# A change to a kernel

A Trainium2 kernel in raw Bass. Each change is traced through the code before it is run; then its result is given, and at the end why.

## The inputs

From the reference program:

~~~python
D_MODEL = 2048
BATCH = 1
SEQ = 256
DEPTH = 1
HEAD_DIM = 128
N_ATTN_HEADS = 8
ATTN_WIDTH = N_ATTN_HEADS * HEAD_DIM
N_CONV_GROUPS = 8
CONV_CH = N_CONV_GROUPS * HEAD_DIM
MIX_WIDTH = ATTN_WIDTH + CONV_CH
IN_COLS = 3 * ATTN_WIDTH + 2 * CONV_CH
CONV_K = 31
MOBA_BLOCK = 256
MOBA_TOPK = 3
Q_CHUNK = 128
D_FF = -(-8 * D_MODEL // (3 * 256)) * 256
N_MOD = 6
RMS_EPS = 1e-6
LN_EPS = 1e-5
NEG_INF = -1e30
CHUNK = 64
N_META = 16
D_ATTN = D_MODEL // 2
ATTN_HEADS = D_ATTN // HEAD_DIM
POOL_WINDOWS = (2, 4, 8, 16)
N_POOL_GROUPS = len(POOL_WINDOWS)
D_POOL = D_MODEL // 2
POOL_GROUP_DIM = D_POOL // N_POOL_GROUPS
D_FF_2 = 11 * D_MODEL // 4
CONV_WIDTH = 3
Q_BLOCK = 128
EPS = 1e-6
SPLIT_SIZES = (D_ATTN, D_ATTN, D_ATTN, ATTN_HEADS, D_POOL, D_MODEL, D_MODEL)
SPLIT_IDX = tuple(int(i) for i in np.cumsum(SPLIT_SIZES)[:-1])
D_IN = sum(SPLIT_SIZES)
F_OFF = 3 * D_ATTN
_drawn_inputs = setup_inputs
def setup_inputs(seed=0):
    out = dict(first_inputs(seed))
    for name, value in second_inputs(seed + 1).items():
        if name != "x":
            out[name + "_2"] = value
    return out
def setup_inputs(seed=0):
    import zlib
    import numpy as np
    out = dict(_drawn_inputs(seed))
    spreads = {}
    factors = {'mix_pre_g': 7.378,
     'mix_post_g': 7.185,
     'conv_b': 4.908,
     'conv_ln_g': 7.377,
     'conv_ln_b': 8.0,
     'ffn_pre_g': 5.957,
     'ffn_post_g': 7.903,
     'mix_pre_g_2': 3.217,
     'mix_post_g_2': 11.642,
     'ffn_pre_g_2': 9.057,
     'ffn_conv_b_2': 21.383,
     'ffn_post_g_2': 65.15}
    for name, (base, spread) in spreads.items():
        noise = np.random.default_rng([zlib.crc32(name.encode()), seed]).standard_normal(out[name].shape)
        drawn = base * np.exp(spread * noise) if base else spread * noise
        out[name] = __import__('jax').numpy.asarray(drawn.astype(out[name].dtype))
    for name, factor in factors.items():
        out[name] = (out[name] * factor).astype(out[name].dtype)
    return out
~~~

## The kernel

This version passes the check below. Parts that the changes do not touch are left out, as marked.

~~~python
import numpy as np
import concourse.bass as bass
from concourse import mybir
from contextlib import ExitStack, contextmanager
D = 2048
KT = D // 128
SEQ, META = 256, 16
ALL = SEQ + META
LIVE0 = META - 2
LIVE = ALL - LIVE0
HD, HEADS = 128, 8
DA = HD * HEADS
# ... lines 13 to 18 left out
MODS = 6
# ... lines 20 to 22 left out
LEAD = 3
# ... lines 24 to 26 left out
QSUM = sum(QW)
# ... lines 28 to 35 left out
TURN_ORDER = ["x", "x", "x"] + ["y", "y", "x"] + ["y", "x"] * 4 + ["y", "y"]
SUM_COLS = ((2, 128), (2, 128), (3, LIVE // 3), (2, 128))
# ... lines 38 to 62 stand in the diff
GROUP_END = [max(n for n, (g, _) in enumerate(W_OUT_ORDER) if g == j) for j in range(8)]
SB, ST = slice(META, ALL), slice(LIVE0, ALL)
SF = slice(META, ALL + 2)
ROW = 320
class Count:
    def __init__(self, start=0):
        self.c, self.i, self.per, self.c0 = start, None, 0, 0
    def enter(self, i, per):
        self.i, self.per, self.c0 = i, per, self.c
    def leave(self, trips):
        assert self.c - self.c0 == self.per, (self.c - self.c0, self.per)
        self.c, self.i = self.c0 + self.per * trips, None
    def at(self, mult=1, add=0):
        base = self.c * mult + add
        return base if self.i is None or not self.per else self.i * (self.per * mult) + base
    def div(self, d, mult, add):
        base = (self.c // d) * mult + add
        if self.i is None or not self.per:
            return base
        assert self.per % d == 0
        return self.i * (self.per // d * mult) + base
    def mod(self, d):
        assert self.i is None or self.per % d == 0
        return self.c % d
    def next(self, n=1, mult=1, add=0):
        self.c += n
        return self.at(mult, add)
# ... lines 90 to 114 left out
    for c, _ in counts:
# ... lines 116 to 118 left out
def build(nc, tokens, params, conv_taps, f_bias, ada_first, ada_w, w_in, w_out, w_gate, w_up, w_down, w_in_2, w_f_2,
# ... lines 120 to 123 left out
    with ctx:
# ... lines 125 to 132 left out
        def place(name, reg, off, shape, dt=f32):
            n = 4
            for s in shape[1:]:
                n *= s
            spans = {"hhi": ("hhi", "hlo")}.get(reg, (reg,))
            assert off + n <= sum(sizes[r] for r in spans), name
            return nc.alloc_sbuf_tensor_at(name, shape, dt, offset=base + region[reg] + off, align_bytes=4)
        def rows(name, reg, off, n, dt=f32r):
# ... lines 141 to 144 left out
        def sem(name):
            return ctx.enter_context(nc.semaphore(name))
# ... lines 147 to 149 left out
        xt = place("xt", "xt", 0, [128, KT, ALL])
# ... lines 151 to 169 left out
        sm1 = place("sm1", "r2", 22784, [128, 128 + SEQ])
        v_t1 = place("v_t1", "r2", 24832, [128, 2, 128])
        p_t1 = place("p_t1", "r2", 25856, [128, 384])
        sq_pair = [place(f"sq_pair{n}", reg, off, [128, 2, 2, SUM_W[n]])
                   for n, (reg, off) in enumerate((("r1", 0), ("r2", 27200), ("r3", 4352), ("r2", 29248)))]
        sq_sum = [place(f"sq_sum{n}", reg, off, [128, 2, SUM_W[n]])
                  for n, (reg, off) in enumerate((("r1", 4096), ("r2", 31296), ("r3", 0), ("r2", 33344)))]
# ... lines 177 to 183 stand in the diff
        hid_lo_b = place("hid_lo_b", "r3", 4288, [128, 4, SEQ], f32r)
        tg = place("tg", "r2", 20992, [128, 4, LIVE])
        tu = place("tu", "r2", 25120, [128, 4, LIVE])
        us = place("us", "r2", 20992, [128, 8, LIVE])
        sigg = place("sigg", "r2", 192, [128, 2, SEQ])
        tap_sum = place("tap_sum", "hlo", 16576, [128, 4, SEQ])
        tap_part = [place(f"tap_part{n}", "r2", off, [128, 4, SEQ]) for n, off in enumerate((33792, 27392))]
# ... lines 191 to 200 left out
        sm = place("sm", "r2", 23936, [128, QSUM])
# ... lines 202 to 217 left out
        pcol = sb("pcol", [128, 7, 128])
        cwt = sb("cwt", [128, AT, CONV_K])
        ident = sb("ident", [128, 128])
        ones = sb("ones", [128, 128])
# ... lines 222 to 228 left out
        mod = sb("mod", [128, MODS, KT])
        cact = sb("cact", [128, KT])
        coef = sb("coef", [128, 4, KT])
        bf = sb("bf", [HEADS, 1])
        mx = sb("mx", [128, 3])
        rs = sb("rs", [128, 3])
        col = sb("col", [128, 2, 3])
        bank = ctx.enter_context(nc.psum_tensor("bank", [128, 8, 512], f32))
        B_S, B_N, B_P, B_V = 4, 5, 6, 7
        adab, ccol, pscale = pcol[:, 0, 0:96], pcol[:, 0, 96:112], pcol[:, 0, 112:120]
        g_mix1, g_mixp1, g_ffn1, g_ffnp1 = (pcol[:, 1, 16 * n:16 * n + 16] for n in range(4))
# ... lines 240 to 250 left out
        c_loaded, rows_loaded = sem("c_loaded"), sem("rows_loaded")
        consts = sem("consts")
        cact_ready = sem("cact_ready")
        pre_loaded = [sem(f"pre_loaded{n}") for n in range(4)]
# ... lines 255 to 261 stand in the diff
        row_copied = sem("row_copied")
        pair_squared, pair_added = sem("pair_squared"), sem("pair_added")
        ada_sum, acc_summed = sem("ada_sum"), sem("acc_summed")
        mod_ready = sem("mod_ready")
        coef_ready, coef_first = sem("coef_ready"), sem("coef_first")
# ... lines 267 to 294 left out
        soft = sem("soft")
        p_masked = sem("p_masked")
        v_copied, p_exp = sem("v_copied"), sem("p_exp")
        p_ready = sem("p_ready")
# ... lines 299 to 326 left out
        def _(sp):
# ... lines 328 to 345 left out
            sp.dma_start(pcol[:, 0, :], params[:, 0, :]).then_inc(c_loaded, 16)
            def pre(i):
                if i >= 4:
                    sp.wait_ge(pre_used if KINDS[i - 4] == "S" else tile_used, NTH[i - 4] + 1)
                sp.dma_start(ada_pre[:, i % 4], ada_first[i]).then_inc(pre_loaded[i % 4], 16)
            def opened(q, g):
                half(block(w_in, q, (N_A if g % 2 else N_G) + g // 2))
            for i in range(7):
                pre(i)
            opened(0, 0)
            pre(7)
# ... lines 357 to 368 stand in the diff
                nums = [sp.snap(i + n) for n in (N_Q, N_K, N_V)]
# ... lines 370 to 430 left out
        def _(gp):
            gp.memset(ident[:, :], 0.0).then_inc(consts, 1)
            gp.memset(ones[:, :], 1.0).then_inc(consts, 1)
# ... lines 434 to 443 left out
            def ada_load(a):
                slot, (part, kt) = ADA_SLOT[a], ADA_ROW[a]
                before = [b for b in range(a) if ADA_SLOT[b] == slot]
                if before and before[-1] in SUMMED:
                    gp.wait_ge(row_added, SUMMED.index(before[-1]) + 1)
                elif before:
                    gp.wait_ge(ada_used, TIMED.index(before[-1]) + 1)
# ... lines 451 to 467 left out
            gp.memset(y[:, :, SB], 0.0).then_inc(y_zero, 1)
# ... lines 469 to 490 left out
            gp.memset(y[:, :, SB], 0.0).then_inc(y_zero, 1)
        @block.scalar
        def _(act):
            halves, done, banks = Count(), Count(RING), Banks()
            def convert():
                if halves.i is None and halves.c >= HALVES:
                    return
                slot = halves.mod(RING)
                act.wait_ge(raw_loaded[slot], halves.div(RING, 16, 16))
                act.wait_ge(half_used, halves.at(1, 1))
                act.activation(w_hi[:, slot], raw[:, slot], ACT.Copy).then_inc(hi_ready, 1)
                halves.next()
# ... lines 503 to 513 left out
            act.dma_start(xt[:, :, :].rearrange("p t n -> p (t n)"), tokens).then_inc(rows_loaded, 16)
            act.dma_start(pcol[:, 1:7, :], params[:, 1:7, :]).then_inc(rows_loaded, 16)
            act.dma_start(cwt[:, :, :], conv_taps).then_inc(rows_loaded, 16)
            act.dma_start(bf[:, :], f_bias).then_inc(rows_loaded, 16)
            def quarters(b, n):
                return bank[:, b, 0:512 if n == 4 else 256].rearrange("p (a b) -> p a b", a=n)
            act.wait_ge(c_loaded, 16)
# ... lines 521 to 527 stand in the diff
                act.activation(stat[:, 0:width], bank[:, B_N, 0:width], ACT.Sqrt, scale=1.0 / n,
                               bias=eps[:, 0:1] if n == D else eps[:, 1:2]).then_inc(root_ready, 1)
            def col_sqrt(step):
                n, w = SUM_COLS[step]
                act.wait_ge(sum_ready, step + 1)
                act.activation(col[0:w, 0, 0:n], bank[0:w, B_N, 0:n], ACT.Sqrt, scale=1.0 / D, bias=eps[0:w, 0:1])\
                   .then_inc(col_root, 1)
            def pair_square(step, j, src, added=None):
# ... lines 536 to 539 left out
                act.activation(sq_pair[step][:, j % 2], src, ACT.Square).then_inc(pair_squared, 1)
# ... lines 541 to 544 left out
            def next_h(step, squared, cols, gain):
# ... lines 546 to 558 left out
                act.activation(stat[:, 0:width], bank[:, B_N, 0:width], ACT.Copy).then_inc(quads_copied, 1)
                root(width, (quads_total, step + 1))
            def h_tile(kt, cols, shift=None):
                act.wait_ge(term_ready, terms.next())
                if shift is None:
                    act.activation(h1_hi[:, kt, :], y[:, kt, cols], ACT.Copy).then_inc(h_hi_ready, 1)
# ... lines 565 to 567 left out
            def copy_rows(n, b):
                act.activation(rows_sb[:, n % 2], bank[:, b, :], ACT.Copy).then_inc(row_copied, 1)
            def copy_first(q):
                act.wait_ge(pre_used, 4 * q + 4)
                act.activation(rows_pre[:, :], bank[:, B_V, :], ACT.Copy).then_inc(row_copied, 1)
            def h_tiles(q, ks):
                act.wait_ge(pre_mod, q + 1)
# ... lines 575 to 584 stand in the diff
            convert()
            h_tiles(0, (3,))
            for q in (1, 2):
# ... lines 588 to 590 left out
                for _ in range(2):
                    convert()
# ... lines 593 to 606 stand in the diff
                    act.wait_ge(ag_up, n)
                act.activation(sigg[:, :, :], both(b), ACT.Sigmoid).then_inc(ag_sig, 1)
# ... lines 609 to 615 left out
            def tap_unit(u):
                g, k = u // ACT_TAPS, u % ACT_TAPS
                j = DVE_TAPS + 1 + k
                if k == 0 and g:
                    act.wait_ge(taps_added, ACT_TAPS * g)
                if k > 2:
                    act.wait_ge(taps_added, u - 2)
                for t in range(4):
                    dst = tap_part[k % 2] if k else tap_sum
                    act.activation(dst[:, t, :], upad[:, 4 * g + t, j:j + SEQ], ACT.Copy,
                                   scale=cwt[:, 4 * g + t, j:j + 1]).then_inc(taps_ready, 1)
            def conv_units(step):
                nonlocal units
                if step in CONV_BEGIN:
                    begin_conv(CONV_BEGIN[step])
                for _ in range(CONV_UNITS[step]):
                    tap_unit(units)
                    units += 1
            for g in range(OPEN):
                act.wait_ge(half_used, done.next())
                if g % 2 == 0:
# ... lines 637 to 643 stand in the diff
                    act.activation(dst, src, ACT.Copy).then_inc(v_copied, 1)
                act.wait_ge(p_masked, masked.next())
                for rows, o, w, j in tiles:
                    act.activation(sm[0:rows, o:o + w], sm[0:rows, o:o + w], ACT.Exp, bias=mx[0:rows, j:j + 1],
                                   accum_out=rs[0:rows, j:j + 1]).then_inc(p_exp, 1)
            def copy_pt(parts):
                act.wait_ge(pt_done, pts.next())
                for dst, src in parts:
                    act.activation(dst, src, ACT.Copy).then_inc(pt_copied, 1)
            def round_out(a_hi, head, width):
                act.wait_ge(o_done, outs.next())
                act.activation(a_hi[:, ds(head), 0:width], bank[:, B_P:B_P + 1, 0:width], ACT.Copy).then_inc(o_hi, 1)
            def attend(n, pair, sm, exp_tiles, v_parts, pt_parts, a_hi, width):
                if n == 4:
                    copy_pt(pt_parts)
                if n == 5:
                    round_out(a_hi, pair * 2, width)
# ... lines 661 to 671 stand in the diff
                    round_out(a_hi, pair * 2 + 1, width)
            attend1 = lambda n, pair: attend(n, pair, sm1, [(128, 0, 128, 0), (128, 128, SEQ, 1)],
                                             [(v_t1[:, :, :], quarters(B_V, 2))],
                                             [(p_t1[:, :], bank[:, B_P, 0:384])], a1_hi, SEQ)
            def heads1(pair, last=False):
                body = 0 if pair is None else pair + 1
                for n in range(12):
                    convert()
                    if last and n == 11:
                        act.activation(warm[:, :], eps[:, 0:1], ACT.Silu)
                    if pair is None and n == 10:
# ... lines 683 to 689 stand in the diff
                    conv_units(OPEN + 12 * body + n)
                    if n in (5, 8, 11):
                        g = n // 4 - 1 + n // 11
                        act.wait_ge(half_used, done.next(4))
                        act.activation(qkv1[:, g], both(g), ACT.Copy).then_inc(bank_free[g], 1)
                    if last and n == 8:
                        for g in range(2):
                            act.wait_ge(cen_ready, 4 * g + 4)
                            act.activation(ln_sq[:, g], cv[:, 4 * g:4 * g + 4, :], ACT.Square).then_inc(ln_squared, 1)
# ... lines 699 to 705 left out
            for n in range(32):
# ... lines 707 to 711 left out
                if n < 2:
                    for t in range(4 * n, 4 * n + 4):
                        act.wait_ge(ln_term, t + 1)
                        act.activation(cv[:, t, :], cv[:, t, :], ACT.Silu, bias=lnb[:, t:t + 1]).then_inc(ln_silu, 1)
# ... lines 716 to 722 stand in the diff
                    act.wait_ge(mod_ready, 2)
                    act.activation(h_hi[0][:, :, ALL:ALL + 1], mod[:, 3].rearrange("p (t a) -> p t a", a=1), ACT.Copy)\
# ... lines 725 to 740 left out
            for j in range(LATE[0], 8):
                scale_y(y1[:, 2 * j, SB], both(j % 3)[:, 0], 2 * j, coef[:, 1]).then_inc(late_scaled, 1)
                scale_y(y1[:, 2 * j + 1, SB], both(j % 3)[:, 1], 2 * j + 1, coef[:, 1]).then_inc(bank_free[j % 3], 1)
# ... lines 744 to 750 left out
            def hid_round(t, hi=hid_hi):
                for o in range(2):
                    act.wait_ge(hid_ready, hids.next())
                    act.activation(hi[:, t + o], hid[:, t + o], ACT.Copy).then_inc(hid_hi_ready, 1)
# ... lines 755 to 779 left out
            def up1(i, b, t, hi=hid_hi):
                for o in range(2):
                    act.wait_ge(bank_free[b + o], banks.read)
                    act.activation(hi[:, t + o], hid[:, t + o], ACT.Copy).then_inc(hid_hi_ready, 1)
            def tap(dst, slot, i, b, t, first):
                for o in range(2):
                    ch = i * 4 + (t + o + first)
                    act.wait_ge(bank_free[b + o], banks.read)
                    act.activation(dst[:, t + o:t + o + 1, :], us[:, slot + o:slot + o + 1, 0:SEQ], ACT.Identity,
                                   scale=pcol[:, 4, ds(ch)], bias=pcol[:, 3, ds(ch)]).then_inc(tap_ready, 1)
# ... lines 790 to 979 left out
            def out_scaled(b, tile):
                for o in range(2):
                    act.activation(y2[:, ds(tile + o), ST], bank[:, b + o:b + o + 1, 0:LIVE], ACT.Copy,
                                   scale=g_mixp2[:, ds(tile + o)]).then_inc(bank_free[b + o], 1)
# ... lines 984 to 994 left out
        def _(dve):
            halves, done, banks = Count(), Count(RING), Banks()
            def convert():
                if halves.i is None and halves.c >= HALVES:
                    return
                slot = halves.mod(RING)
                dve.wait_ge(hi_ready, halves.at(1, 1))
                dve.tensor_tensor(w_lo[:, slot], raw[:, slot], fp(w_hi[:, slot]), ALU.subtract).then_inc(lo_ready, 1)
                halves.next()
# ... lines 1004 to 1015 left out
            dve.memset(rs[:, :], 0.0).then_inc(half_used, RING)
# ... lines 1017 to 1025 left out
            def finish_first(q):
                dve.wait_ge(ada_sum, parts_done.next())
                dve.tensor_tensor(mod[:, 0, 4 * q:4 * q + 4], bank[:, B_V, 496:500], adab[:, 4 * q:4 * q + 4],
                                  ALU.add).then_inc(pre_mod, 1)
            def shift_term(kt):
                dve.scalar_tensor_tensor(out=y[:, ds(kt), SB], in0=xt[:, ds(kt), SB], scalar=coef[:, 0, ds(kt)],
                                         in1=rstd[:, 0:SEQ].rearrange("p (a n) -> p a n", a=1),
                                         op0=ALU.mult, op1=ALU.mult).then_inc(term_ready, 1)
# ... lines 1034 to 1055 left out
            def next_x(step, src, cols, h_cols=None, gain=None, late=()):
                width = cols.stop - cols.start
                def normed(p):
                    if p >= LATE[step]:
                        dve.wait_ge(*late[p - LATE[step]])
                    dve.tensor_tensor(src[:, 2 * p:2 * p + 2, cols], src[:, 2 * p:2 * p + 2, cols], two(bank[:, B_N], width),
                                      ALU.mult).then_inc(y_normed, 1)
# ... lines 1063 to 1068 left out
                for q in range(4):
# ... lines 1070 to 1074 left out
                    for p in pairs:
                        dve.wait_ge(y_normed, 8 * step + p + 1)
                        dve.tensor_tensor(xt[:, 2 * p:2 * p + 2, cols], xt[:, 2 * p:2 * p + 2, cols],
                                          src[:, 2 * p:2 * p + 2, cols], ALU.add).then_inc(x_ready, 1)
# ... lines 1079 to 1094 left out
            dve.wait_ge(rows_loaded, 64)
            def scale_tile(kt):
                i = [n for n in range(len(KINDS)) if KINDS[n] == "C"][kt]
                dve.wait_ge(pre_loaded[i % 4], 16 * (i // 4 + 1))
                dve.tensor_tensor_reduce(out=ada_pre[:, i % 4], in0=ada_pre[:, i % 4], in1=c_row[:, :], scale=1.0,
# ... lines 1100 to 1130 stand in the diff
            scale_tile(3)
            y_tile(3)
            h_low(3)
            for q in (1, 2):
# ... lines 1135 to 1146 left out
                finish_first(q)
                scale_tile(4 * q + 3)
                y_tile(4 * q + 3)
# ... lines 1150 to 1178 stand in the diff
                dve.wait_ge(conv_begun, 4 * g + n % 4 + 1)
                if n >= 4:
                    dve.wait_ge(conv_step, 1 + i - 3)
                dve.scalar_tensor_tensor(out=cv[:, t, :], in0=upad[:, t, j:j + SEQ], scalar=cwt[:, t, j:j + 1],
                                         in1=cv[:, t, :], op0=ALU.mult, op1=ALU.add).then_inc(conv_step, 1)
# ... lines 1184 to 1190 left out
            def conv_join(g):
                dve.wait_ge(taps_added, ACT_TAPS * g + ACT_TAPS - 1)
# ... lines 1193 to 1195 left out
            rows, slot_loads = Count(SUMMED_4), [Count() for _ in range(ADA_RING)]
            for a in range(3 * KT):
                slot_loads[ADA_SLOT[a]].next()
            summed = 0
            def early_row(first=False):
                nonlocal summed
                a = SUMMED[summed]
                slot, kt = ADA_SLOT[a], ADA_ROW[a][1]
                dve.wait_ge(ada_loaded[slot], 16 * (a // ADA_RING + 1))
# ... lines 1205 to 1210 stand in the diff
                                                  in1=acc[:, :], op0=ALU.mult, op1=ALU.add)
                op.then_inc(row_added, 1)
                summed += 1
            def ada_row(dst, slot, kt):
                dve.wait_ge(ada_loaded[slot], slot_loads[slot].next(1, 16))
                dve.wait_ge(row_added, rows.at())
                dve.scalar_tensor_tensor(out=dst[:, :], in0=ada_raw[:, slot], scalar=cact[:, ds(kt)],
                                         in1=dst[:, :], op0=ALU.mult, op1=ALU.add).then_inc(row_added, 1)
                rows.next()
# ... lines 1220 to 1243 left out
            scored, soft_n, exped, outs = (Count() for _ in range(4))
            def softmax_max(sm, parts, tiles, rows):
# ... lines 1246 to 1250 left out
                for o, w, src in parts:
                    dve.scalar_tensor_tensor(out=sm[0:rows, o:o + w], in0=src, scalar=SCALE, in1=bias[0:rows, o:o + w],
                                             op0=ALU.mult, op1=ALU.add).then_inc(soft, 1)
                dve.wait_ge(soft, soft_n.next(len(parts)))
                for o, w, j in tiles:
                    dve.reduce_max(mx[0:rows, j:j + 1], sm[0:rows, o:o + w], AX.X).then_inc(soft, 1)
                dve.wait_ge(soft, soft_n.next(len(tiles)))
                n = len(tiles)
                dve.tensor_scalar(mx[0:rows, 0:n], mx[0:rows, 0:n], -1.0, None, ALU.mult).then_inc(p_masked, 1)
            def softmax_norm(sm, tiles, rows):
                n = len(tiles)
# ... lines 1262 to 1268 stand in the diff
                dve.wait_ge(o_hi, outs.next())
                dve.tensor_tensor(a_lo[:, ds(head), 0:width], bank[:, B_P:B_P + 1, 0:width],
                                  fp(a_hi[:, ds(head), 0:width]), ALU.subtract).then_inc(o_lo, 1)
            def attend(n, pair, sm, parts, tiles, rows, a_hi, a_lo, width):
# ... lines 1273 to 1281 left out
            def fold(a, b):
                dve.tensor_tensor(ln_sum[:, :, :], a, b, ALU.add).then_inc(ln_added, 1)
                dve.wait_ge(ln_added, folds.next())
                dve.tensor_tensor(ln_sum[:, 0:2, :], ln_sum[:, 0:2, :], ln_sum[:, 2:4, :], ALU.add).then_inc(ln_added, 1)
                folds.next()
            for body in range(4):
                for n in range(12):
# ... lines 1289 to 1291 left out
                    if body and n not in (3, 7):
                        attend1(n, body - 1)
                    if body == 0 and n == 11:
                        dve.wait_ge(consts, 8)
                    if body == 1 and n == 2:
                        finish(2)
                        dve.wait_ge(mod_ready, 1)
# ... lines 1299 to 1304 stand in the diff
                        fold(cv[:, 0:4, :], cv[:, 4:8, :])
                    if body == 3 and n == 9:
                        dve.wait_ge(ln_squared, 2)
                        fold(ln_sq[:, 0], ln_sq[:, 1])
                    if body == 3 and n == 7:
                        dve.wait_ge(mu_sum, 1)
                        dve.tensor_scalar(stat[:, 0:SEQ], bank[:, B_N, 0:SEQ], 1.0 / DA, None, ALU.mult).then_inc(stat_ready, 1)
# ... lines 1312 to 1314 left out
                    if body == 3 and n == 11:
                        inverse(SEQ)
                        for t in range(AT):
                            dve.scalar_tensor_tensor(out=cv[:, t, :], in0=cv[:, t, :], scalar=lng[:, t:t + 1],
                                                     in1=rstd[:, 0:SEQ], op0=ALU.mult, op1=ALU.mult).then_inc(ln_term, 1)
                done.next(12)
            added = 0
            for n in range(32):
# ... lines 1323 to 1345 left out
                if n == 28:
# ... lines 1347 to 1349 left out
                    dve.scalar_tensor_tensor(out=coef[:, 2], in0=mod[:, 4], scalar=1.0, in1=g_ffn1,
                                             op0=ALU.add, op1=ALU.mult).then_inc(coef_ready, 1)
# ... lines 1352 to 1393 left out
            def first1():
# ... lines 1395 to 1399 left out
                def terms(q):
                    for kt in range(4 * q, 4 * q + 4):
                        dve.scalar_tensor_tensor(out=y[:, kt, SB], in0=xt[:, kt, SB], scalar=coef[:, 2, kt:kt + 1],
                                                 in1=rstd2[:, 0:SEQ], op0=ALU.mult, op1=ALU.mult).then_inc(term_ready, 1)
# ... lines 1404 to 1645 left out
            def mix(body):
# ... lines 1647 to 1651 left out
                for o in range(2):
                    dve.wait_ge(bank_free[b + o], banks.read)
                    dve.tensor_tensor(gp_s[:, o:o + 1], gp_s[:, o:o + 1], ga_s[:, o:o + 1], ALU.add).then_inc(m_ready, 1)
# ... lines 1655 to 1694 left out
            for m, (c, t) in enumerate(TURNS):
# ... lines 1696 to 1698 left out
                dve.scalar_tensor_tensor(out=part, in0=bank[:, m % 4, :], scalar=col[:, 1, t:t + 1], in1=part,
                                         op0=ALU.mult, op1=ALU.add).then_inc(out_ready, 1)
        @block.tensor
        def _(pe):
# ... lines 1703 to 1727 left out
            def quarter(q, x_hi, x_lo, cols, n_kt=KT, kt0=0, ready=None):
                if ready is not None:
                    pe.wait_ge(ready[0], ready[1] + 4 * q + 4)
                half(lambda kt: x_hi[:, kt, cols], lambda kt: x_lo[:, kt, cols],
                     range(kt0 + 4 * q, kt0 + 4 * q + 4), cols.stop - cols.start, q == 0, q == n_kt // 4 - 1)
            def ada_products(rows, slot, kt, b):
                for g in range(4):
                    mm = pe.matmul(bank[32 * g:32 * g + 32, b, :], cact[:, kt:kt + 1].to_broadcast([128, 32]),
                                   rows[:, slot, 512 * g:512 * g + 512], start=kt == 0, stop=kt == KT - 1)
                return mm
            def ada_row(n, b):
                a = TIMED[n]
                slot = ADA_SLOT[a]
                pe.wait_ge(ada_loaded[slot], 16 * (a // ADA_RING + 1))
                ada_products(ada_raw, slot, ADA_ROW[a][1], b).then_inc(ada_used, 1)
# ... lines 1743 to 1754 left out
            def piece(p):
                i, q, pc = [n for n in range(len(KINDS)) if KINDS[n] == "S"][p], p // 4, p % 4
                pe.wait_ge(pre_loaded[i % 4], 16 * (i // 4 + 1))
                if q and pc == 0:
                    pe.wait_ge(pre_mod, q)
                for r in range(4):
                    kt = 4 * pc + r
                    mm = pe.matmul(bank[32 * r:32 * r + 32, B_V, :],
                                   cact[:, kt:kt + 1].to_broadcast([128, 32]), ada_pre[:, i % 4, 512 * r:512 * r + 512],
                                   start=pc == 0, stop=pc == 3)
                mm.then_inc(pre_used, 1)
# ... lines 1766 to 1771 left out
            def opened(g, q):
                slot = halves.mod(RING)
                b = OPEN_BANK[g]
                pe.wait_ge(lo_ready, halves.at(1, RING + 1))
                for k in range(4):
                    kt = 4 * q + k
                    pe.wait_ge(h_ready, kt + 1)
                    for o in range(2):
                        wh = w_hi[:, slot, k, o * 128:o * 128 + 128]
                        wl = w_lo[:, slot, k, o * 128:o * 128 + 128]
                        dst, first, end = bank[:, b, 256 * o:256 * o + 256], kt == 0 and o == 0, kt == KT - 1
                        pe.matmul(dst, wh, h1_hi[:, kt, :], start=first, stop=False, skip_group_check=True)
                        pe.matmul(dst, wh, h1_lo[:, kt, :], start=False, stop=False, skip_group_check=True)
                        mm = pe.matmul(dst, wl, h1_hi[:, kt, :], start=False, stop=end, skip_group_check=True)
                mm.then_inc(half_used, 1)
                halves.next()
            for n in range(4):
                for k in range(4):
# ... lines 1790 to 1801 stand in the diff
            pe.wait_ge(root_ready, 1)
            for q in (1, 2):
                piece(4 * q)
                opened(0, q - 1)
                piece(4 * q + 1)
                opened(1, q - 1)
                opened(2, q - 1)
                piece(4 * q + 2)
                opened(3, q - 1)
                piece(4 * q + 3)
                opened(4, q - 1)
# ... lines 1813 to 1824 stand in the diff
            ada = 0
            for g in range(OPEN):
                if g == 2:
                    pe.wait_ge(ag_sig, 1)
                if g >= 2:
                    ada_row(ada, B_N)
# ... lines 1831 to 1841 left out
            def turn_p(n_tiles, parts):
                pe.wait_ge(p_ready, probs_n.next(n_tiles))
                for dst, src in parts:
                    rows = src.shape[0]
# ... lines 1846 to 1890 left out
            def sum_rows(n):
                pe.wait_ge(row_added, n)
                for g in range(4):
                    mm = pe.matmul(bank[32 * g:32 * g + 32, 3, :], ones[:, 0:32], acc[:, 512 * g:512 * g + 512],
                                   start=False, stop=True)
                mm.then_inc(acc_summed, 1)
            for body in range(4):
                v_ready = used[2]
                for n in range(12):
                    if body == 0 and n == 0:
                        pe.wait_ge(ag_sig, 3)
                    if body == 0 and n == 4:
                        pe.wait_ge(ag_up, 3)
                    if body == 0 and n == 8:
# ... lines 1905 to 1918 stand in the diff
                        pe.wait_ge(ln_added, 2 if n == 7 else 4)
                        for t in range(2):
                            mm = pe.matmul(bank[:, B_N, 0:SEQ], ones[:, :], ln_sum[:, t, :], start=t == 0, stop=t == 1)
# ... lines 1922 to 1978 left out
            def turn_x(m):
                if m >= 3:
                    pe.wait_ge(x_copied, m - 2)
                turn(X_BANKS[m % 3], xt, *TURNS[m]).then_inc(x_turned, 1)
# ... lines 1983 to 2159 left out
def first_parts(w):
    shift = w[:, :D].reshape(4, 4, 128, 4, 512).transpose(3, 0, 2, 1, 4).reshape(KT, 128, D)
    scale = w[:, D:2 * D].T.reshape(KT, 128, D)
# ... lines 2163 to 2202 left out
~~~

## The check

Each version is built for the chip and then run in the instruction-level simulator with its race detector on. The run must end, and the outputs must be finite and agree with the reference within bounds. A version can fail by a data race, a semaphore race, a deadlock, NaN or inf, wrong values, a read of memory that it has not written, or a refusal by the build. The simulator fills memory that was never written with NaN and refuses most reads of bytes that still belong to an earlier tile. The race detector takes semaphore waits and drains, with what follows from them, as order. Queue order serves between TensorE's matmuls and transposes, except in the row-tile case below; on another engine it does not order a compute instruction's write after an earlier compute instruction's read, whatever the distance. It also counts as data races, when nothing orders them, two engines on one PSUM bank and 32-partition quadrant, reads included; two matmuls from different row tiles of one tiling mode into one bank and quadrant; and two Pool instructions in which different Q7 cores both read or both write the same 16 partitions, the cores being counted from each operand's start partition. A wait on an engine's compute instruction covers its earlier compute instructions. Most reads of SBUF or PSUM bytes last written under another tensor's name are refused, padding included.

## Change 1, to the kernel above

~~~diff
--- before.py
+++ after.py
@@ -38,25 +38,26 @@
 ADA_ROW = [(part, a) for part in range(2, 6) for a in range(KT)]
 ADA_RING = 3
 ADA_SLOT = [a % 3 for a in range(3 * KT)] + [a % 2 for a in range(KT)]
-ADA_HEADS = (range(10), (0, 3, 6, 9), (0, 3, 6, 9), (7, 10))
-ADA_HEADS_ROWS = (1, 2, 2, 1)
+ADA_HEADS = (tuple(range(10)), (0, 0, 4, 4, 9, 9), (0, 0, 4, 4, 9, 9), (5, 7, 9, 11))
+ADA_HEADS_ADDED = ((), (2, 6), (2, 6), ())
 OPEN = 8
 OPEN_BANK = (5, 4, 2, 3, 0, 1, 6, 7)
-KINDS = "SSCSCSCC" * 3 + "SSSSCCCC"
+KINDS = "SCSCSSCC" + "SSCSCSCC" * 3
+LOADED = {1: (1,), 2: (2,), 3: (3, 4), 4: (5,), 5: (6,), 6: (7, 8), 7: (9,)}
 NTH = [KINDS[:i].count(KINDS[i]) for i in range(len(KINDS))]
 ADA_OUT = (5, 8)
-ADA_ADDED = (2, 4, 6, 8, 10, 12, 14, 16, 18, 20, 21, 22)
-SUMMED = [a for a in range(2 * KT + 2, 4 * KT) if a not in (2 * KT + 4, 2 * KT + 6)]
+ADA_ADDED = (6, 8, 10, 12, 14, 16, 18, 19, 20, 21)
+SUMMED = [a for a in range(4 * KT) if KT < a < 2 * KT and a % 8 in (2, 5) or a == 2 * KT + 5 or a >= 2 * KT + 7]
 TIMED = [a for a in range(4 * KT) if a not in SUMMED]
+SUMMED_3 = sum(a < 2 * KT for a in SUMMED)
 SUMMED_4 = sum(a < 3 * KT for a in SUMMED)
-ACT_TAPS = 20
+ACT_TAPS = 22
 DVE_TAPS = CONV_K - 1 - ACT_TAPS
 CONV_STEPS = 4 * DVE_TAPS + ACT_TAPS
-CONV_OPS = (0, 0, 0, 0, 1, 2, 3, 3, 3, 4, 3, 4, 3, 4, 3, 4, 3, 4, 2, 2, 3, 2, 2, 4, 2, 2, 3, 2,
-            2, 4, 2, 2, 3, 2, 2, 4, 2, 2, 3, 2, 2, 4, 2, 2, 3, 3, 2, 2, 2, 0, 0, 0, 0, 0, 0, 0)
-CONV_UNITS = (0, 0, 0, 0, 0, 2, 1, 1, 1, 1, 2, 1, 1, 1, 1, 1, 1, 1, 1, 1, 1, 0, 2, 0, 0, 2, 1, 1,
-              1, 1, 0, 1, 1, 1, 1, 0, 1, 1, 1, 0, 2, 0, 1, 1, 1, 1, 0, 1, 0, 0, 0, 0, 0, 0, 0, 0)
-SOFT_STEPS = 1 + 2 + 1
+CONV_OPS = (0, 0, 0, 0, 1, 2, 3, 3, 3, 3, 4, 3, 3, 3, 4, 3, 3, 3, 2, 2, 3, 2, 1, 3, 2, 1, 1, 3,
+            3, 3, 2, 2, 3, 2, 1, 3, 2, 1, 1, 3, 3, 3, 2, 2, 3, 2, 2, 2, 2, 0, 0, 0, 0, 0, 0, 0)
+CONV_UNITS = (0, 0, 0, 0, 2, 1, 1, 1, 1, 1, 1, 2, 1, 1, 2, 1, 1, 2, 0, 2, 0, 1, 1, 0, 2, 0, 1, 1,
+              1, 1, 1, 1, 1, 1, 1, 1, 0, 0, 2, 0, 2, 1, 1, 1, 1, 0, 1, 1, 0, 0, 0, 0, 0, 0, 0, 0)
 CONV_BEGIN = {4: 0, 22: 1}
 W_OUT_ORDER = [(j, 0) for j in range(3)] + [(j, q) for j in range(3) for q in (2, 3)] + [(j, 1) for j in range(3)] \
     + [(j, q) for j in range(3, 8) for q in range(4)]
@@ -177,7 +178,6 @@
         ln_sum = place("ln_sum", "r2", 33792, [128, 4, SEQ])
         ln_sq = place("ln_sq", "r1", 0, [128, 2, 4, SEQ])
         sq_four = place("sq_four", "r2", 4096, [128, 4, 4, SEQ])
-        sq_all = place("sq_all", "r2", 20480, [128, 4, SEQ])
         sq2 = place("sq2", "r3", 29856, [128, 2, LIVE])
         x_t = place("x_t", "r3", 8448, [128, 2, D])
         hid_hi_b = place("hid_hi_b", "r3", 192, [128, 4, SEQ], f32r)
@@ -255,7 +255,7 @@
         pre_used, tile_used = sem("pre_used"), sem("tile_used")
         c_spread, c_copied = sem("c_spread"), sem("c_copied")
         pre_mod = sem("pre_mod")
-        four_squared, four_added, four_summed = sem("four_squared"), sem("four_added"), sem("four_summed")
+        four_squared, four_summed = sem("four_squared"), sem("four_summed")
         ag_sig, ag_up = sem("ag_sig"), sem("ag_up")
         ada_loaded = [sem(f"ada_loaded{n}") for n in range(ADA_RING)]
         ada_used, row_added = sem("ada_used"), sem("row_added")
@@ -357,12 +357,13 @@
             for q in range(1, 4):
                 for n in range(8):
                     pre(8 * q + n)
-                    if 0 < n < 7:
+                    if q < 3 and 0 < n < 7:
                         opened(q - 1, n)
+                    if q == 3:
+                        for m in LOADED.get(n, ()):
+                            opened(max(m - 7, 0) if m > 6 else 2, min(m, 7))
                 if q < 3:
                     opened(q, 0)
-            for q in range(3):
-                opened(q, 7)
             for g in range(8):
                 opened(3, g)
             with loop(sp, 4, (halves, 12)) as i:
@@ -521,7 +522,6 @@
             act.activation(cact[:, :], ccol, ACT.Silu).then_inc(cact_ready, 1)
             act.wait_ge(consts, 5)
             act.activation(warm[:, :], eps[:, 0:1], ACT.Sqrt)
-            act.wait_ge(rows_loaded, 64)
             terms = Count()
             def root(width, ready, n=D):
                 act.wait_ge(*ready)
@@ -575,10 +575,11 @@
                 for k in ks:
                     h_tile(4 * q + k, SB, mod[:, 0])
             for n in range(4):
-                act.activation(sq_four[:, n], xt[:, 4 * n:4 * n + 4, SB], ACT.Square).then_inc(four_squared, 1)
-            for n in range(4):
                 act.wait_ge(c_spread, n + 1)
                 act.activation(c_row[:, 512 * n:512 * n + 512], bank[:, n, :], ACT.Copy).then_inc(c_copied, 1)
+            act.wait_ge(rows_loaded, 64)
+            for n in range(4):
+                act.activation(sq_four[:, n], xt[:, 4 * n:4 * n + 4, SB], ACT.Square).then_inc(four_squared, 1)
             root(SEQ, (four_summed, 1))
             copy_first(0)
             h_tiles(0, (0, 1, 2))
@@ -593,14 +594,18 @@
                 h_tiles(q, (0, 1, 2))
                 convert()
                 h_tiles(q, (3,))
-            for _ in range(3):
+            for _ in range(5):
                 convert()
             copy_first(3)
-            for k in range(4):
-                convert()
-                h_tiles(3, (k,))
+            convert()
+            h_tiles(3, (0, 1))
+            for _ in range(2):
+                convert()
+            h_tiles(3, (2,))
+            convert()
+            h_tiles(3, (3,))
             done.next(3 * OPEN)
-            for _ in range(LEAD + 2):
+            for _ in range(LEAD):
                 convert()
             def gate_sigmoid(b, n):
                 if n:
@@ -637,7 +642,7 @@
                     gate_sigmoid(OPEN_BANK[g], g // 2)
                 convert()
                 conv_units(g)
-            vs, masked, pts, outs, inverted = (Count() for _ in range(5))
+            vs, masked, pts, outs = Count(), Count(), Count(), Count()
             def exps(sm, tiles, v_parts):
                 act.wait_ge(v_done, vs.next())
                 for dst, src in v_parts:
@@ -661,11 +666,6 @@
                     act.wait_ge(v_done, vs.at(1, 1))
                 if n in (2, 6):
                     exps(sm, exp_tiles, v_parts)
-                if n in (3, 7) and sm is sm1:
-                    act.wait_ge(soft, inverted.next(SOFT_STEPS))
-                    for rows, o, w, j in exp_tiles:
-                        act.activation(sm[0:rows, o:o + w], sm[0:rows, o:o + w], ACT.Copy, scale=rs[0:rows, j:j + 1])\
-                           .then_inc(p_ready, 1)
                 if n == 8:
                     copy_pt(pt_parts)
                 if n == 9:
@@ -683,7 +683,7 @@
                         act.wait_ge(ada_used, KT)
                         copy_rows(2, B_N)
                     if last and n == 1:
-                        act.wait_ge(ada_used, 2 * KT)
+                        act.wait_ge(acc_summed, 1)
                         copy_rows(3, 3)
                     if pair is not None:
                         attend1(n, pair)
@@ -716,7 +716,7 @@
                         act.wait_ge(ln_silu, t + 1)
                         act.activation(c_hi[:, t, SB], cv[:, t, :], ACT.Copy).then_inc(mix_hi, 1)
                 if n == 25:
-                    act.wait_ge(acc_summed, 1)
+                    act.wait_ge(acc_summed, 2)
                     act.wait_ge(mod_ready, 1)
                     copy_rows(4, 3)
                 if n == 12:
@@ -1100,31 +1100,24 @@
                                          scalar=0.0, op0=ALU.mult, op1=ALU.add,
                                          accum_out=mod[:, 1, kt:kt + 1]).then_inc(tile_used, 1)
                 dve.wait_ge(tile_used, kt + 1)
-                dve.tensor_scalar(coef[:, 3, kt:kt + 1], mod[:, 1, kt:kt + 1], adab[:, KT + kt:KT + kt + 1], 1.0, ALU.add, ALU.add)\
-                   .then_inc(coef_first, 1)
-                dve.wait_ge(coef_first, 2 * kt + 1)
-                dve.tensor_tensor(coef[:, 0, kt:kt + 1], coef[:, 3, kt:kt + 1], g_mix1[:, kt:kt + 1], ALU.mult)\
-                   .then_inc(coef_first, 1)
+                dve.scalar_tensor_tensor(out=coef[:, 0, kt:kt + 1], in0=mod[:, 1, kt:kt + 1], scalar=coef[:, 3, kt:kt + 1],
+                                         in1=g_mix1[:, kt:kt + 1], op0=ALU.add, op1=ALU.mult).then_inc(coef_first, 1)
             def y_tile(kt):
-                dve.wait_ge(coef_first, 2 * kt + 2)
+                dve.wait_ge(coef_first, kt + 2)
                 shift_term(kt)
             def h_low(kt):
                 h_rest(kt, SB, mod[:, 0])
-            for n in range(1, 4):
-                dve.wait_ge(four_squared, n + 1)
-                if n > 1:
-                    dve.wait_ge(four_added, n - 1)
-                dve.tensor_tensor(sq_all[:, :, :], sq_four[:, 0] if n == 1 else sq_all[:, :, :], sq_four[:, n], ALU.add)\
-                   .then_inc(four_added, 1)
+            dve.tensor_scalar(coef[:, 3], adab[:, KT:2 * KT], 1.0, None, ALU.add).then_inc(coef_first, 1)
             dve.wait_ge(c_copied, 4)
+            dve.wait_ge(coef_first, 1)
             scale_tile(0)
             scale_tile(1)
             inverse(SEQ)
             y_tile(0)
             y_tile(1)
+            finish_first(0)
             scale_tile(2)
             y_tile(2)
-            finish_first(0)
             for k in range(3):
                 h_low(k)
             convert()
@@ -1150,29 +1143,31 @@
                 convert()
                 for k in range(4):
                     h_low(4 * q + k)
-            for _ in range(3):
-                convert()
+            convert()
             scale_tile(12)
             y_tile(12)
-            convert()
-            finish_first(3)
+            for _ in range(3):
+                convert()
             scale_tile(13)
             y_tile(13)
-            h_low(12)
-            convert()
-            h_low(13)
+            for _ in range(2):
+                convert()
+            finish_first(3)
             scale_tile(14)
             y_tile(14)
+            h_low(12)
+            h_low(13)
             convert()
-            h_low(14)
+            convert()
             scale_tile(15)
             y_tile(15)
+            h_low(14)
             convert()
             h_low(15)
             done.next(3 * OPEN)
             dve.wait_ge(h_ready, KT)
             dve.memset(upad[:, :, 0:CONV_K - 1], 0.0).then_inc(conv_step, 1)
-            for _ in range(LEAD + 2):
+            for _ in range(LEAD):
                 convert()
             def conv_tap(g, n):
                 j, t, i = 1 + n // 4, 4 * g + n % 4, 4 * DVE_TAPS * g + n
@@ -1205,6 +1200,8 @@
                 if summed:
                     dve.wait_ge(row_added, summed)
                 if first:
+                    if summed:
+                        dve.wait_ge(acc_summed, 1)
                     op = dve.tensor_scalar(acc[:, :], ada_raw[:, slot], cact[:, kt:kt + 1], None, ALU.mult)
                 else:
                     op = dve.scalar_tensor_tensor(out=acc[:, :], in0=ada_raw[:, slot], scalar=cact[:, kt:kt + 1],
@@ -1262,7 +1259,7 @@
                 dve.wait_ge(p_exp, exped.next(n))
                 dve.reciprocal(rs[0:rows, 0:n], rs[0:rows, 0:n]).then_inc(soft, 1)
                 dve.wait_ge(soft, soft_n.next())
-                for o, w, j in tiles if sm is not sm1 else ():
+                for o, w, j in tiles:
                     dve.tensor_scalar(sm[0:rows, o:o + w], sm[0:rows, o:o + w], rs[0:rows, j:j + 1], None, ALU.mult)\
                        .then_inc(p_ready, 1)
             def out_rest(a_hi, a_lo, head, width):
@@ -1299,6 +1296,8 @@
                         dve.tensor_tensor(coef[:, 1], mod[:, 2], g_mixp1, ALU.mult).then_inc(coef_ready, 1)
                     if body == 3 and n == 4:
                         finish(3, 3)
+                    if n in ADA_HEADS_ADDED[body]:
+                        early_row(summed == 0)
                     conv_ops(OPEN + 12 * body + n)
                     if body == 3 and n == 5:
                         dve.wait_ge(taps_added, 2 * ACT_TAPS)
@@ -1790,12 +1789,15 @@
                     mm = pe.matmul(bank[:, n, 128 * k:128 * k + 128],
                                    cact[:, 4 * n + k:4 * n + k + 1].to_broadcast([128, 128]), ident[:, :], start=True, stop=True)
                 mm.then_inc(c_spread, 1)
-            for n in range(3):
-                piece(n)
-            pe.wait_ge(four_added, 3)
-            for t in range(4):
-                mm = pe.matmul(bank[:, B_N, 0:SEQ], ones[:, :], sq_all[:, t, :], start=t == 0, stop=t == 3)
+            piece(0)
+            piece(1)
+            for n in range(4):
+                pe.wait_ge(four_squared, n + 1)
+                for t in range(4):
+                    mm = pe.matmul(bank[:, B_N, 0:SEQ], ones[:, :], sq_four[:, n, t, :], start=n == 0 and t == 0,
+                                   stop=n == 3 and t == 3)
             mm.then_inc(four_summed, 1)
+            piece(2)
             piece(3)
             pe.wait_ge(spread_ready, 5)
             turn_first(0)
@@ -1813,12 +1815,18 @@
                 turn_first(q)
                 opened(5, q - 1)
                 opened(6, q - 1)
-            for n in range(4):
-                piece(12 + n)
-                opened(n, 2)
+            piece(12)
+            opened(0, 2)
+            piece(13)
+            opened(1, 2)
+            opened(2, 2)
+            piece(14)
+            opened(3, 2)
+            piece(15)
+            opened(4, 2)
             turn_first(3)
-            for g in (4, 5, 6):
-                opened(g, 2)
+            opened(5, 2)
+            opened(6, 2)
             pe.wait_ge(pre_mod, 4)
             for q in range(3):
                 opened(7, q)
@@ -1905,14 +1913,15 @@
                         pe.wait_ge(ag_up, 4)
                     if body == 1 and n == 1:
                         turn_rows(2, B_N)
+                    if body == 3 and n == 0:
+                        sum_rows(SUMMED_3)
                     if body == 3 and n == 3:
                         turn_rows(3, 3)
                     if body == 3 and n == 5:
                         pe.wait_ge(mod_ready, 2)
-                    if n in ADA_HEADS[body]:
-                        for _ in range(ADA_HEADS_ROWS[body]):
-                            ada_row(ada, 3 if body else B_N)
-                            ada += 1
+                    for _ in range(ADA_HEADS[body].count(n)):
+                        ada_row(ada, 3 if body else B_N)
+                        ada += 1
                     if body:
                         attend1(n, v_ready)
                     if body == 3 and n in (7, 10):
~~~

### Trace

1. The hunks in order.
 - Tables: `ADA_HEADS`, `KINDS`, `LOADED`, `SUMMED`/`TIMED`, `SUMMED_3`, the tap split and the conv schedules.
 - `sq_all` and `four_added` go.
 - SP: new order of third-quarter loads.
 - ACT: `rows_loaded` wait and squares move after the `c_row` copies; converts are redistributed; sm1 normalisation is removed; `acc_summed` thresholds change.
 - DVE: `coef[:, 3]` becomes one early op over `adab`; converts are redistributed; `early_row` runs in the bodies; sm1 is normalised on DVE.
 - PE: squares are summed directly in bank 5; pieces are reordered; `sum_rows(SUMMED_3)` goes to bank 3.

2. Tables. `KINDS` holds 16 S and 16 C. `SUMMED` is 18, 21, 26, 29, 37 and 39..63, so `SUMMED_3`=4 and `SUMMED_4`=14. `TIMED` has 34 entries. PE issues 6 in the open loop, then 10+6+6+4=26, which is 32; the other two match `ADA_OUT`. Part 2 has 16 timed rows (6+10) and part 3 has 12 (6+6). DVE adds 4 in the bodies and 10 through `ADA_ADDED`, giving 14. The counts agree.

3. Conv tables. `DVE_TAPS`=8 and `CONV_STEPS`=54. `CONV_OPS` sums to 61+47=108. `CONV_UNITS` sums to 26+18=44=2·22. Group 0's 22 units end at step 22. Unit 22 starts at step 24, and the 54th DVE operation falls at step 23, so `taps_added` 22 can arrive. The order inside `conv_ops` is left out.

4. Does the new SP order stall? Consumption stays halves 0..23: `opened(2,1..6)` are 15..20, then (0,7), (1,7), (2,7). The last octet is S12 S13 C12 S14 C13 S15 C14 C15. `pre(28)` waits for piece 12, `pre(29)` for piece 13, `pre(30)` for C12 and `pre(31)` for piece 14. PE runs piece 12, half 14, piece 13, halves 15 and 16, piece 14, half 17, piece 15, half 18. Each wait points to work whose load precedes it. Third-quarter converts are 9+3 on ACT (5+1+2+1, then `LEAD`) and 9+3 on DVE (1+3+2+2+1, then `LEAD`), against 7+5 each before. `finish_first(3)` waits on `turn_first(3)`, which needs `copy_first(3)`; ACT issues that after five converts and DVE's seventh needs ACT's sixth, right after that copy. No cycle follows.

5. First quarter: `finish_first(0)` now precedes `scale_tile(2)`. It needs piece 3, which is load 5 and waits for C0, already used by `scale_tile(0)`. This closes.

6. Bank 5: the sum reads `sq_four` after `four_squared` n+1. ACT's `root` waits for `four_summed`, and `pe.wait_ge(root_ready, 1)` precedes `opened(0, 0)` on bank 5. The same wait covers ACT's earlier copies of banks 0..3.

7. Softmax: reciprocal, wait on `soft`, then two DVE scalings give two `p_ready`. The next accumulation into `rs` on ACT follows `p_masked`, and that wait covers DVE's earlier reads. This holds.

8. Summed rows. PE takes 16, 17 at body 1 n=0 and 19, 20 at n=4, while DVE takes 18 at n=2 and 21 at n=6; body 2 mirrors it. Each slot's previous user has been issued by then. `sum_rows(4)` at body 3 n=0 precedes ACT's wait `acc_summed` 1. The restart of `acc` waits for `acc_summed` 1, so its overwrite follows PE's read. Part 4's row 32 at n=5 follows PE's `mod_ready` 2 wait. By the accumulation rule of the Trainium skill's PSUM page, the flag-less sum adds on bits set by row 16 onwards; row 31's stop changes nothing on the chip. Whether the check minds an addition after a stop is not printed. The placement of `acc` is also left out.

9. The early coefficient. The new line `dve.tensor_scalar(coef[:, 3], adab[:, KT:2 * KT], 1.0, None, ALU.add)` stands before `dve.wait_ge(c_copied, 4)`. Who writes `adab`? It is `pcol[:, 0, 0:96]`, loaded by `sp.dma_start(pcol[:, 0, :], params[:, 0, :]).then_inc(c_loaded, 16)`. DVE's printed wait in front is `dve.wait_ge(rows_loaded, 64)`. Its 64 come from four ACT DMAs: `xt`, `pcol[:, 1:7]`, `cwt`, `bf`. None of these writes row 0 of `pcol`.

10. Could `rows_loaded` imply `c_loaded`? ACT issues those four DMAs before `act.wait_ge(c_loaded, 16)`, so nothing of `c_loaded` flows into them. The Trainium skill's DMA page says that transfers are ordered by their completion semaphores and not by engine or queue. The SP transfer and these four are thus unordered with one another.

11. What ordered it before? The first printed use of `adab` sat in `scale_tile(0)`, after `four_squared` waits and `c_copied` 4. ACT raises those after its `c_loaded` wait, so order came through ACT. The diff removes the `four_squared` waits from DVE and puts the new read ahead of `c_copied`. The later `coef_first` wait only orders the result. A direct DVE wait on `c_loaded` or `cact_ready` in the unprinted setup would close this; no printed line does, and the earlier code needed none there.

12. The coefficient arithmetic is right: `(mod + (adab + 1)) * g_mix1`, with `coef_first` 1 for the base and kt+2 for each tile. The fault is in ordering only. In time the small load probably lands before `xt`, so values may be right, but the detector counts order.

13. Weighing: loads, converts, conv tables, rows and softmax close on printed lines. The `adab` read against the SP DMA write has no printed order, and it is the first DVE work after `rows_loaded`. A data race on `pcol` row 0 is the forecast. What remains uncertain is an unprinted wait, the place of `acc` and the check's view of bank 3's group.

Verdict before the run: it fails with a data race (chance of passing: 35 in 100).

### Result

The version failed with a data race.

~~~text
RaceCondition: Single-core race (core 0)
READ(pcol) without proper synchronization with prior op WRITE(pcol) that updates c_loaded to 16, but this READ only waited on c_loaded >= 0. The prior op is SDMA packets on HWDGE queue of SP (qSPDynamicHW) engines 0,1,2,3,4,5,6,7,8,9,10,11,12,13,14,15 (#0 on engine 0).
Prior Instruction I-131 :  SP DMACopy out=[dt.float32@pcol_set:[[896, 128], [1, 128]]] in=[dt.float32@in_params_set:[[896, 128], [1, 128]]] queue=qSPDynamicHW mode=Copy oob_is_err=True cce_op=AluOpType.bypass single_packet=False ant_dge_precooked=True  update:S[c_loaded]+=16
Current Instruction I-4584 : DVE TensorScalarPtr wait:S[rows_loaded]>=64 out=[dt.float32@coef_set+48:[[64, 128], [1, 16]]] in=[dt.float32@pcol_set+16:[[896, 128], [1, 16]], 1] op0=AluOpType.add reverse0=False op1=AluOpType.bypass reverse1=False apply_transpose=False is_tensor_scalar_addr=False is_scalar_tensor_tensor=False is_tensor_tensor_scan=False negate_second_output=False  update:S[coef_first]++1
~~~

## Why change 1 failed

Another version passed the same check. Against the failing version:

~~~diff
--- before.py
+++ after.py
@@ -58,7 +58,7 @@
             3, 3, 2, 2, 3, 2, 1, 3, 2, 1, 1, 3, 3, 3, 2, 2, 3, 2, 2, 2, 2, 0, 0, 0, 0, 0, 0, 0)
 CONV_UNITS = (0, 0, 0, 0, 2, 1, 1, 1, 1, 1, 1, 2, 1, 1, 2, 1, 1, 2, 0, 2, 0, 1, 1, 0, 2, 0, 1, 1,
               1, 1, 1, 1, 1, 1, 1, 1, 0, 0, 2, 0, 2, 1, 1, 1, 1, 0, 1, 1, 0, 0, 0, 0, 0, 0, 0, 0)
-CONV_BEGIN = {4: 0, 22: 1}
+CONV_BEGIN = {4: 0, 21: 1}
 W_OUT_ORDER = [(j, 0) for j in range(3)] + [(j, q) for j in range(3) for q in (2, 3)] + [(j, 1) for j in range(3)] \
     + [(j, q) for j in range(3, 8) for q in range(4)]
 GROUP_END = [max(n for n, (g, _) in enumerate(W_OUT_ORDER) if g == j) for j in range(8)]
@@ -1107,6 +1107,7 @@
                 shift_term(kt)
             def h_low(kt):
                 h_rest(kt, SB, mod[:, 0])
+            dve.wait_ge(c_loaded, 16)
             dve.tensor_scalar(coef[:, 3], adab[:, KT:2 * KT], 1.0, None, ALU.add).then_inc(coef_first, 1)
             dve.wait_ge(c_copied, 4)
             dve.wait_ge(coef_first, 1)
@@ -1732,7 +1733,7 @@
             def ada_products(rows, slot, kt, b):
                 for g in range(4):
                     mm = pe.matmul(bank[32 * g:32 * g + 32, b, :], cact[:, kt:kt + 1].to_broadcast([128, 32]),
-                                   rows[:, slot, 512 * g:512 * g + 512], start=kt == 0, stop=kt == KT - 1)
+                                   rows[:, slot, 512 * g:512 * g + 512], start=kt == 0, stop=kt == KT - 1 and b == B_N)
                 return mm
             def ada_row(n, b):
                 a = TIMED[n]
~~~

The reported pair is a DVE read of `pcol` against the SP DMA that fills it. The change places `dve.tensor_scalar(coef[:, 3], adab[:, KT:2 * KT], 1.0, None, ALU.add)` ahead of `dve.wait_ge(c_copied, 4)`. `adab` is `pcol[:, 0, 0:96]`, written by `sp.dma_start(pcol[:, 0, :], params[:, 0, :]).then_inc(c_loaded, 16)`: I-131 in the message, read by I-4584.

I-4584 waits only for `rows_loaded` 64. That count comes from four ACT DMAs (`xt`, `pcol[:, 1:7, :]`, `cwt`, `bf`), which ACT issues before its own `act.wait_ge(c_loaded, 16)`, so it carries nothing of `c_loaded`. Hence "only waited on c_loaded >= 0".

On the printed lines, the kernel before the change first read `adab` in `scale_tile(0)`, after waits on `four_squared` and `c_copied` 4, both raised by ACT after its `c_loaded` wait. The change removed the former and moved the read ahead of the latter.

The added `dve.wait_ge(c_loaded, 16)` cures this: 16 is the full count of that DMA. The passing version also moves `CONV_BEGIN` from 22 to 21 and drops the stop of rows outside `B_N`; neither line touches the reported pair, and the runs do not tell whether either was needed. The deciding rule is in the message and in the Trainium skill's DMA page: the completion semaphore shows that data has landed, and the completion of DMAs of another queue, issued without a wait for it, does not. A chip is exposed too, since the read could take stale bytes. The small load likely lands first; not run.

The trace in hindsight. The forecast was right, by the real cause. Steps 9 to 11 decided it: the `adab` read, the four DMAs behind `rows_loaded`, and the ACT path that gave order before. The message settles step 11's doubt: no unprinted DVE wait on `c_loaded` or `cact_ready` stood in front of the read. The counts hold on recount: 34 timed and 30 summed rows, 54 conv steps, sums 108 and 44, 9+3 converts on each engine.

Step 4's "DVE's seventh needs ACT's sixth" rests on the left-out bodies of the `for q in (1, 2)` loops: `halves.at(1, 1)` makes DVE's nth convert overall wait for ACT's nth, so if both engines enter the third quarter with equal counts it is DVE's sixth, with the same conclusion. Step 3 rests on the order inside `conv_ops`. Step 8's doubts about where `acc` lies and about bank 3's group were not settled by this run, which stopped at the race; the passing version avoids the second by leaving row 31 without its stop.

To carry over. When a change hoists a read of a DMA-loaded tile to an earlier point on its engine, or drops waits in front of it, check that a wait still ahead of it covers that tile's own load semaphore. A wait on other DMAs into the same tensor, issued on another queue and without a wait for that load, does not.
